# Hybrid token mixer with output projection and cross-attention to memory

A Trainium2 kernel in Tile, and a series of changes to it. Each change is traced through the code, then its result is given.

The kernel normalizes prompt and sample rows, projects them in three column chunks, and feeds a gated recurrence, an attention part and a pooling part into `C`, followed by an output projection with residual and cross-attention to memory. The F32 operands of `mm3` are split into a high and a low F32R tile, and `mm3` sums three products per contraction block in one PSUM bank. Python generators managed by `Sched` decide the order in which instructions are traced; `yield` of a name suspends a task until that name is in `sch.done`. Weight blocks stream through the two-slot tags `wraw`, `whi` and `wlo`, prefetched two blocks ahead on `SP`. The framework derives the semaphores from tracked tile accesses and gives each tile its slot at its first write.

## The inputs

The reference program's inputs, by name, type and shape:

~~~text
x_prompt: float32 [1, 1024, 1024]
x_sample: float32 [1, 64, 1024]
mem_prompt: float32 [1, 256, 1024]
cache_sb_k: float32 [1, 1, 128, 4, 64]
cache_sb_v: float32 [1, 1, 128, 4, 64]
state_hgrn: float32 [1, 1, 4, 128, 128]
state_pool: float32 [1, 1, 15, 256]
cache_mem_k: float32 [1, 1, 256, 4, 256]
cache_mem_v: float32 [1, 1, 256, 4, 256]
norm_mix_pre: float32 [1, 1024]
norm_mix_post: float32 [1, 1024]
w_in: float32 [1, 1024, 3584]
hgrn_lb_logits: float32 [1, 512]
hgrn_onorm_g: float32 [1, 512]
w_pool: float32 [1, 4, 64, 64]
pool_scale: float32 [1, 256]
w_out: float32 [1, 1024, 1024]
norm_x_pre: float32 [1, 1024]
norm_x_post: float32 [1, 1024]
norm_mem: float32 [1, 1024]
w_xq: float32 [1, 1024, 1024]
w_xk: float32 [1, 1024, 1024]
w_xv: float32 [1, 1024, 1024]
w_xo: float32 [1, 1024, 1024]
~~~

## The kernel

This version passes the check below. Parts that the changes do not touch are left out, as marked.

~~~python
from contextlib import ExitStack
import concourse.bass as bass
import concourse.tile as tile
from concourse import mybir
from concourse.masks import make_identity
from concourse._compat import with_exitstack
F32 = mybir.dt.float32
F32R = mybir.dt.float32r
BF16 = mybir.dt.bfloat16
AF = mybir.ActivationFunctionType
ALU = mybir.AluOpType
AX = mybir.AxisListType
P = 128
D = 1024
KT = D // P
SEQ = 1024
SMP = 64
T = SEQ + SMP
NT = 9
NMEM = 256
EPS = 1e-6
QSCALE = 128 ** -0.5
NEG = -1e30
PIECES = ((0, 3), (3, 6), (6, 8))
CHUNKS = ((0, 384), (384, 384), (768, 320))
URGENT = 1500
TABLE = {AF.Exp: 0, AF.Sigmoid: 2, AF.Ln: 5, AF.Silu: 18}
LEVELS = (64, 32, 16, 8, 4, 2)
FINE = (16, 8, 4, 2)
KEYS = SEQ + P + SMP
XT = 5
WARM = 14
COL = dict(aq=0, af=512, ai=1024, ag=1536, bq=2048, bk=2304, bv=2560, bg=2816, cu=3072, cg=3328)
def _rows(i):
    return P if i < 8 else SMP
class Sched:
    class Task:
        def __init__(self, gen, name, slack=0.0):
            self.gen, self.name, self.dep, self.wait = gen, name, {}, None
            self.slack = slack
    def __init__(self):
        self.t = dict(PE=0.0, ACT=0.0, DVE=0.0, POOL=0.0)
        self.tasks, self.cur, self.done = [], None, {}
    def op(self, eng, cost):
        d = self.cur.dep if self.cur is not None else {}
        start = max([self.t[eng]] + [v for e, v in d.items() if e != eng])
        self.t[eng] = start + cost
        d[eng] = start + cost
        return d[eng]
    def fresh(self, **dep):
        self.cur.dep = dict(dep)
    def spawn(self, gen, name, slack=0.0):
        t = Sched.Task(gen, name, slack)
        t.dep = dict(self.cur.dep) if self.cur is not None else {}
        self.tasks.insert(len(self.tasks) - 1 if self.tasks else 0, t)
    def ready(self, t):
        if t.wait is not None:
            if t.wait not in self.done:
                return None
            return max([self.done[t.wait]] + [v for e, v in t.dep.items() if e != "PE"]) + t.slack
        return max([0.0] + [v for e, v in t.dep.items() if e != "PE"]) + t.slack
    def run(self, main):
# ... lines 63 to 94 left out
):
    nc = tc.nc
    PE, ACT, DVE, POOL, SP = nc.tensor, nc.scalar, nc.vector, nc.gpsimd, nc.sync
    xp, xs = x_prompt[0], x_sample[0]
    def xrows(i):
        return xp[i * P:(i + 1) * P, :] if i < 8 else xs[:, :]
    def yrows(i):
        return y_prompt[0, i * P:(i + 1) * P, :] if i < 8 else y_sample[0]
    class TP:
        def __init__(self, name, side):
            self.cm = tc.tile_pool(name=name, bufs=1, side=side, reuse_waits="tile")
            self.p = self.cm.__enter__()
        def __call__(self, shape, dt, tag, bufs=1):
            return self.p.tile(shape, dt, tag=tag, name=tag, bufs=bufs)
        def close(self):
            self.cm.__exit__(None, None, None)
# ... lines 111 to 113 left out
    ps = ctx.enter_context(tc.tile_pool(name="ps", bufs=1, space=bass.MemoryType.PSUM))
    dram = ctx.enter_context(tc.tile_pool(name="scratch", bufs=1, space=bass.MemoryType.DRAM))
    x1d = dram.tile([T, D], F32, name="x1d")
    mkd = dram.tile([D, NMEM], F32, name="mkd")
    mvd = dram.tile([NMEM, D], F32, name="mvd")
    sch = Sched()
    cur = {}
    def ps_mm():
        return ps.tile([P, 512], F32, tag="mm", name="mm", bufs=3)
    def ps_tp():
        return ps.tile([P, 512], F32, tag="tp", name="tp", bufs=2)
    def ps_hg():
        return ps.tile([P, 512], F32, tag="hg", name="hg", bufs=3)
    def free(ap):
        n = 1
        for d in ap.shape[1:]:
            n *= d
        return n
    def mm(out, lhsT, rhs, start, stop, cost=None):
        n, m = free(rhs), free(lhsT)
        if cost is None:
            if lhsT.dtype == F32:
                cost = 0.04 if m <= 32 and n <= 32 else max(0.125 if m <= 64 else 0.22, n / 600.0)
            else:
                cost = max(0.113 if m > 64 else 0.06, n / 2400.0 + 0.005)
        sch.op("PE", cost)
        cur['PE'] = PE.matmul(out, lhsT=lhsT, rhs=rhs, start=start, stop=stop, skip_group_check=True)
    def tr(out, in_, n):
        sch.op("PE", 0.11)
        PE.transpose(out, in_, ident[:n, :n])
    def act(out, in_, func, **kw):
        t = TABLE.get(func)
        sw = 1.3 if t is not None and t != cur.get("table") else 0.0
        if t is not None:
            cur["table"] = t
        sch.op("ACT", 0.2 + sw + free(in_) / 1200.0)
        cur['ACT'] = ACT.activation(out, in_, func, **kw)
    def tt(out, a, b, op):
        sch.op("DVE", 0.07 + free(out) / 960.0)
        cur['DVE'] = DVE.tensor_tensor(out=out, in0=a, in1=b, op=op)
    def stt(out, a, s, b, op0, op1):
        sch.op("DVE", 0.07 + free(out) / 960.0)
        DVE.scalar_tensor_tensor(out=out, in0=a, scalar=s, in1=b, op0=op0, op1=op1)
    def tsc(out, a, s, op):
        sch.op("DVE", 0.07 + free(out) / 1920.0)
        DVE.tensor_scalar(out=out, in0=a, scalar1=s, scalar2=None, op0=op)
    def copy(out, a):
        sch.op("DVE", 0.07 + free(out) / 960.0)
        DVE.tensor_copy(out, a)
    def sub(out, a, b):
        tt(out, a, b, ALU.subtract)
    def urgent():
        return tc.high_priority(offset=URGENT)
    with tc.high_priority(offset=10 * URGENT):
# ... lines 168 to 228 left out
    C = keep([P, NT, KT, P], F32, "C")
    def load_gain(pool, src, tag="gain", bufs=1):
        t = pool([P, D], F32, tag, bufs)
        SP.dma_start(t, src[0:1, :].broadcast_to([P, D]))
        return t
    def wload(src):
        raw = wpool([P, KT, P], F32, "wraw", 2)
        SP.dma_start(raw, src)
        return raw
    def split(src, hi, lo):
        act(hi, src, AF.Copy)
        sub(lo, src, hi.bitcast(F32))
    def wblock(src, offset=None):
        save, sch.cur = sch.cur, Sched.Task(None, "w")
        with tc.high_priority(offset=URGENT if offset is None else offset):
            raw = wload(src)
            hi = wpool([P, KT, P], F32R, "whi", 2)
            lo = wpool([P, KT, P], F32R, "wlo", 2)
            split(raw, hi, lo)
        dep, sch.cur = sch.cur.dep, save
        return hi, lo, dict(dep)
    def small():
        return const([P, 8], F32, "small", 8)
    def warm(n):
        t, wz = ps_mm(), ones.bitcast(BF16)
        for _ in range(n):
            sch.op("PE", 0.2)
            cur['PE'] = PE.matmul(t[:, :256], lhsT=wz[:, :P], rhs=wz, start=True, stop=True, skip_group_check=True)
    def rstd_of(ms, n, w=1, more=None):
        r = small()
        sch.op("POOL", 0.6)
        if more is None:
            POOL.tensor_scalar(out=r[:n, :w], in0=ms, scalar1=EPS, scalar2=None, op0=ALU.add)
        else:
            POOL.tensor_scalar(out=r[:n, :w], in0=ms, scalar1=more, scalar2=EPS, op0=ALU.add, op1=ALU.add)
        POOL.tensor_tensor(out=r[:n, :w], in0=r[:n, :w], in1=mhalf[:n, :w], op=ALU.pow)
        return r
    def norm_rows(src, n, gain, hn, junk=None):
        ms = small()
        act((hn if junk is None else junk)[:n], src, AF.Square, scale=D ** -0.5, accum_out=ms[:n, 0:1])
        r = rstd_of(ms[:n, 0:1], n)
        stt(hn[:n], src, r[:n, 0:1], gain[:n], ALU.mult, ALU.mult)
    def transpose_split(hn, n, half, dhi, dlo, c0):
        pt = ps_tp().rearrange("p (k t) -> p k t", t=P)
        for k in range(4):
            kk = half * 4 + k
            tr(pt[:, k, :n], hn[:n, kk * P:(kk + 1) * P], n)
        ks = slice(half * 4, half * 4 + 4)
        split(pt[:, :, :n], dhi[:, ks, c0:c0 + n], dlo[:, ks, c0:c0 + n])
    def mm3(out, ops, every=0):
        n, cnt = len(ops), 0
        for i, (ahi, alo, bhi, blo) in enumerate(ops):
            mm(out, ahi, bhi, i == 0, False)
            mm(out, ahi, blo, False, False)
            mm(out, alo, bhi, False, i == n - 1)
            cnt += 3
            if every and cnt >= every and i < n - 1:
                cnt = 0
                yield None
    def run(gen):
        for _ in gen:
            pass
    def c_parts(t0, n):
        full = n // P
        out = [(t0 // P, 0, full, P)]
        if n % P:
            out.append((t0 // P + full, full * P, 1, n % P))
        return out
    def hgrn(h, st, hp, hgc):
# ... lines 298 to 304 left out
        def prep(gi):
# ... lines 306 to 308 left out
            def g(tag, bufs=1):
                return hp([P, 512], F32, tag, bufs)[:, :width]
            G = g("G", 2)
            sch.op("DVE", 0.07 + width / 480.0)
            DVE.tensor_tensor_scan(G, reset[:, :width], lf, 0.0, ALU.mult, ALU.add)
            M = g("M")
            sub(M, lk, G)
            Gc = G.rearrange("p (c t) -> p c t", t=csz)
            E = {}
# ... lines 318 to 346 left out
        def pause(us):
            sch.cur.dep["EV"] = sch.t["PE"] + us
            yield None
        def pe1(gi):
# ... lines 351 to 354 left out
            AT = hp([P, 4, P], F32, "AT", 1)
            for c0 in range(0, nch, 2):
                cn = min(2, nch - c0)
                pB = ps_hg()[:, :384].rearrange("p (c l t) -> p c l t", l=6, t=32)
                for c in range(cn):
                    o = (c0 + c) * csz
                    for li, b in enumerate(FINE):
                        for i in range(nq):
                            sl = slice(o + 32 * i, o + 32 * i + 32)
                            mm(pB[32 * i:32 * i + 32, c, li, :], E[b][:, sl], E[b][:, sl], True, True)
                    for i in range(nq):
                        sl = slice(o + 32 * i, o + 32 * i + 32)
                        mm(pB[32 * i:32 * i + 32, c, 4:6, :], k[:, sl], qf[:, :, sl], True, True)
                    yield from pause(0.9)
                msk = hp([P, 2, 6, 32], F32, "msk")
                tt(msk[:csz, :cn].rearrange("p c l t -> p c (l t)"),
# ... lines 371 to 380 left out
            for c in range(nch):
                o = c * csz
                if csz == P:
                    mm(pA[0:64, c, 64:128], E[64][:, o:o + 64], E[64][:, o + 64:o + 128], True, True)
                for s in range(0, csz, 64):
                    mm(pA[s:s + 32, c, s + 32:s + 64], E[32][:, o + s:o + s + 32], E[32][:, o + s + 32:o + s + 64],
                       True, True)
            if csz == P:
# ... lines 389 to 397 left out
        def pe2a(gi, S):
# ... lines 399 to 402 left out
            for c in range(nch):
                mm(pS[:, c, :], x["Kt"][:csz, c * P:(c + 1) * P], V[:csz, v0 + c, :], True, True)
            x["S"] = [S]
            for c in range(nch):
# ... lines 407 to 411 left out
                S = Sn
                x["S"].append(S)
        def pe2b(gi):
# ... lines 415 to 419 left out
            for c in range(nch):
                o, S = c * csz, x["S"][c]
                mm(pO[:csz, c, :], AT[:csz, c, :csz], V[:csz, v0 + c, :], True, S is None)
                if S is not None:
                    mm(pO[:csz, c, :], Qh[:, o:o + csz], S, False, True)
            o_sb = hp([P, 4, P], F32, "o_sb", 1)
            ms = small()
# ... lines 427 to 432 left out
        def pe3(gi):
            t0, width, csz, v0 = groups[gi]
            nch = width // csz
            o_sb = ctxs[gi]["o"]
            pT = ps_tp().rearrange("p (c t) -> p c t", t=P)
            for c in range(nch):
                tr(pT[:, c, :csz], o_sb[:csz, c, :], csz)
            i0 = t0 // P
            cs = C[:, i0:i0 + nch, h, :csz]
            stt(cs, pT[:, :nch, :csz], onorm[:, h:h + 1], cs, ALU.mult, ALU.mult)
        prep(0)
        yield None
        yield from pe1(0)
        prep(1)
        yield None
        pe2a(0, None)
        yield None
        pe2b(0)
        yield from pe1(1)
        prep(2)
        yield None
# ... lines 454 to 457 left out
        pe2b(1)
        SP.dma_start(p_hgrn[0, 0, h], ctxs[1]["S"][-1])
        yield from pe1(2)
        yield None
        pe3(1)
        pe2a(2, S0)
        yield None
        pe2b(2)
        SP.dma_start(s_hgrn[0, 0, h], ctxs[2]["S"][-1])
        yield None
        pe3(2)
    def sb_all(ops, pool):
        units = []
        for pair in range(2):
            for i in range(NT):
# ... lines 473 to 475 left out
                ps_ = [(lo, W)] if lo == 0 else [(lo, W), (0, lo)]
                for pi, (s0, s1) in enumerate(ps_):
                    units.append(dict(pair=pair, i=i, base=base, s0=s0, n=s1 - s0, first=pi == 0,
                                      last=pi == len(ps_) - 1, prev=[None, None]))
        for a, b in zip(units[:-1], units[1:]):
            b["before"] = a
        def scores(u):
# ... lines 483 to 486 left out
            qs = slice(i * P, i * P + nq)
            ks = slice(u["base"] + u["s0"], u["base"] + u["s0"] + n)
            for pi, (q, k) in enumerate(((qh, kh), (qh, kl), (ql, kh))):
                for e in range(2):
                    own = slice(64 * e, 64 * e + 64)
                    mm(zs[e][:nq, :n], q[own, qs], k[own, ks], pi == 0, pi == 2 and not u["first"])
            if u["first"]:
                for z in zs:
                    mm(z[:nq, n - nq:n], cur["masks"][0][:nq, :nq], cur["masks"][1][:nq, :nq], False, True)
            for e, z in enumerate(zs):
                s = pool([P, 512], F32, "sm", 7)
                m = pool([P, 512], F32, "sm", 7)
# ... lines 499 to 527 left out
        def values(u):
# ... lines 529 to 533 left out
            for c in range(npc):
                for e in range(2):
                    own = slice(64 * e, 64 * e + 64)
                    first, last = u["first"] and c == 0, u["last"] and c == npc - 1
                    if i < 8:
                        mm(po[own, :nq], vb[:, u["s0"] // P + c, own], u["wT"][e][:, c, :], first, last, 0.147)
                    elif c == 0:
                        mm(po[own, :nq], cv[:, own], u["wT"][e][:, 0, :nq], first, last, 0.1)
                    else:
                        mm(po[own, :nq], vb[:SMP, 8, own], u["wT"][e][:SMP, 1, :nq], first, last, 0.1)
            if u["last"]:
                cs = C[:, i, 4 + u["pair"], :nq]
# ... lines 546 to 548 left out
        for k in range(nu + 2):
            if k < nu:
                if units[k]["pair"] == 1 and units[k - 1]["pair"] == 0:
                    yield "bv1"
                ready = dict(sch.cur.dep)
# ... lines 554 to 558 left out
            yield None
    def proj(wb, c, hT, every=6):
        t0, n = CHUNKS[c]
        o = ps_mm()
        hhi, hlo = hT[c]
        yield from mm3(o[:, :n], [(wb[0][:, k], wb[1][:, k], hhi[:, k, :n], hlo[:, k, :n]) for k in range(KT)], every)
        cur["o"] = o
    def gate_out(o, k, t0, n):
        for (i0, off, cnt, w) in c_parts(t0, n):
            act(C[:, i0:i0 + cnt, k, :w], o[:, off:off + cnt * w].rearrange("p (i t) -> p i t", t=w), AF.Silu)
    def token_major(src, dst):
        for i0 in range(0, NT, 4):
            pt = ps_tp().rearrange("p (c t) -> p c t", t=P)
            cn = min(NT, i0 + 4) - i0
            n = _rows(i0)
            for i in range(i0, i0 + cn):
                tr(pt[:n, i - i0, :], src[:, i * P:i * P + n], P)
            act(dst[:n, i0:i0 + cn, :], pt[:n, :cn, :], AF.Copy)
    def main():
        big = TP("hT", "left")
        hT = [(big([P, KT, n], F32R, f"hhi{c}"), big([P, KT, n], F32R, f"hlo{c}")) for c, (_, n) in enumerate(CHUNKS)]
        pool = TP("start", "right")
        names = [("mk", i) for i in range(KT)] + [("cu", 0), ("cu", 1)] + [("mv", i) for i in range(KT)]
        for h in range(4):
            names += [("af", h), ("aq", h), ("ai", h), ("ag", h)]
        names += [("cg", 0), ("cg", 1), ("bg", 0), ("bg", 1)]
        names += [("bq", 0), ("bk", 0), ("bv", 0), ("bq", 1), ("bk", 1), ("bv", 1)]
        wq, first = {}, []
        def prefetch(i):
            if i < len(names):
                kind, j = names[i]
                src = w_xk[j] if kind == "mk" else w_xv[j] if kind == "mv" else w_in[COL[kind] // P + j]
                if i < 2:
                    wq[i] = [wpool([P, KT, P], F32, "wraw", 2), wpool([P, KT, P], F32R, "whi", 2),
                             wpool([P, KT, P], F32R, "wlo", 2), {}]
                    first.append(wq[i])
                    for ks in (slice(0, 4), slice(4, 8)):
                        SP.dma_start(wq[i][0][:, ks], src[:, ks])
                else:
                    wq[i] = wblock(src)
        xts = {}
        tiles = [("mem", i) for i in range(2)] + [("x", i) for i in range(NT)]
        def load_tile(ti):
            if ti < len(tiles):
                kind, i = tiles[ti]
                xts[ti] = pool([P, D], F32, "xt", XT)
                n = P if kind == "mem" else _rows(i)
                SP.dma_start(xts[ti][:n], mem_prompt[0, i * P:(i + 1) * P, :] if kind == "mem" else xrows(i))
        def prep_all():
            sch.fresh()
            gT = pool([P, KT], F32, "gT")
            def mem_T(i, half):
                pt = ps_tp().rearrange("p (k t) -> p k t", t=P)
                for k in range(4):
                    kk = half * 4 + k
                    tr(pt[:, k], xts[i][:, kk * P:(kk + 1) * P], P)
                return pt
            with urgent(), tc.manual_schedule(engines={PE.engine, ACT.engine, DVE.engine}):
                warm(WARM)
                pg = ps_hg()
                for k in range(KT):
                    mm(pg[:, k:k + 1], gmrow[:, k * P:(k + 1) * P], ones[0:1, 0:1], True, True)
                copy(gT, pg[:, :KT])
                warm(2)
                pts = [mem_T(0, 0), mem_T(0, 1)]
                for half in range(2):
                    for k in range(4):
                        kk = half * 4 + k
                        act(mhi[:, kk, 0:P], pts[half][:, k], AF.Copy, scale=gT[:, kk:kk + 1])
                        stt(mlo[:, kk, 0:P], pts[half][:, k], gT[:, kk:kk + 1], mhi[:, kk, 0:P].bitcast(F32),
                            ALU.mult, ALU.subtract)
                warm(4)
                pts = [mem_T(1, 0), mem_T(1, 1)]
                warm(12)
                xgs = []
                for half in range(2):
                    ks = slice(half * 4, half * 4 + 4)
                    xg = g1.rearrange("p (k t) -> p k t", t=P)[:, ks]
                    tt(xg, pts[half], gT[:, ks].unsqueeze(2).broadcast_to([P, 4, P]), ALU.mult)
                    xgs.append(xg)
                wraw, whi, wlo, _ = first[0]
                act(whi[:, 0:4], wraw[:, 0:4], AF.Copy)
                for half in range(2):
                    ks = slice(half * 4, half * 4 + 4)
                    act(mhi[:, ks, P:NMEM], xgs[half], AF.Copy)
                    sub(mlo[:, ks, P:NMEM], xgs[half], mhi[:, ks, P:NMEM].bitcast(F32))
                    if half == 0:
                        act(whi[:, 4:8], wraw[:, 4:8], AF.Copy)
                        sub(wlo[:, 0:4], wraw[:, 0:4], whi[:, 0:4].bitcast(F32))
                sub(wlo[:, 4:8], wraw[:, 4:8], whi[:, 4:8].bitcast(F32))
                last = [cur["PE"], cur["ACT"], cur["DVE"]]
            def behind():
                st = ExitStack()
                for ins in last:
                    st.enter_context(tc.issue_after(ins.ins))
                return st
            cur["behind"] = behind
            sch.done["mem"] = max(sch.cur.dep.values())
            yield None
            with urgent(), behind():
                split(*first[1][:3])
                first[1][3].update(sch.cur.dep)
                pr = ps_tp()
                for i in range(2):
                    ms = small()
                    act(pool([P, D], BF16, "junk", 1), xts[i], AF.Square, scale=D ** -0.5, accum_out=ms[:, 0:1])
                    load_tile(i + XT)
                    r = rstd_of(ms[:, 0:1], P)
                    dg = pool([P, P], F32, "dg", 2)
                    tsc(dg, ident, r[:, 0:1], ALU.mult)
                    mm(pr[:, i * P:(i + 1) * P], ones, dg, True, True)
                act(rbm, pr[:, :NMEM], AF.Copy)
            sch.done["rbm"] = max(sch.cur.dep.values())
            with behind():
                for hf in range(2):
                    cs = slice(hf * 512, hf * 512 + 512)
                    pg = ps_hg()
                    mm(pg, ones[32:33, :], g1row[:, cs], True, True)
                    act(g1[:, cs], pg, AF.Copy)
            yield None
            for ti, (kind, i) in list(enumerate(tiles))[2:]:
                sch.fresh()
                n = _rows(i)
                x = xts[ti]
                with behind():
                    norm_rows(x[:n], n, g1, x, pool([P, D], BF16, "junk", 1))
                yield None
                for half in range(2):
# ... lines 687 to 690 left out
                yield None
        mhi = pool([P, KT, NMEM], F32R, "mhi")
        mlo = pool([P, KT, NMEM], F32R, "mlo")
        rbm = pool([P, NMEM], F32, "rbm")
        g1 = pool([P, D], F32, "g1")
        rows = pool([33, D], F32, "rows")
        gmrow, g1row = rows[0:1], rows[32:33]
        with tc.high_priority(offset=10 * URGENT):
            ACT.dma_start(gmrow, norm_mem)
            ACT.dma_start(g1row, norm_mix_pre)
# ... lines 701 to 712 left out
        def pooled(j, u):
            invw, invcnt, wpl, pscale = cur["pool"]
            for (c0, dst) in ((pad + SEQ - 15, p_pool), (so + SMP - 15, s_pool)):
                SP.dma_start(dst[j * P:(j + 1) * P, :], u[:, c0:c0 + 15])
            s1 = pool([P, tot], F32, "s1", 1)
            s2 = pool([P, tot], F32, "s2", 1)
# ... lines 719 to 721 left out
            shift = 2
            nlev = 2 * j + 1
            for lev in range(nlev):
                lo += shift
                if lev == nlev - 1:
                    tt(b[64:P, lo:], a[64:P, lo:], a[64:P, lo - shift:tot - shift], ALU.add)
                    copy(b[0:64, lo:], a[0:64, lo:])
                else:
                    tt(b[:, lo:], a[:, lo:], a[:, lo - shift:tot - shift], ALU.add)
                a, b = b, a
                shift *= 2
            stt(b[:, 0:SEQ], a[:, pad:pad + SEQ], invw[:, j:j + 1], u[:, pad:pad + SEQ], ALU.mult, ALU.subtract)
            tt(b[:, 0:16], a[:, pad:pad + 16], invcnt[:, j, :], ALU.mult)
            sub(b[:, 0:16], b[:, 0:16], u[:, pad:pad + 16])
            stt(b[:, SEQ:T], a[:, so:so + SMP], invw[:, j:j + 1], u[:, so:so + SMP], ALU.mult, ALU.subtract)
            yield None
            for (t0, n) in CHUNKS:
                y = ps_hg()
                mm(y[:, :n], wpl[:, j, :], b[:, t0:t0 + n], True, True)
                for (i0, off, cnt, w) in c_parts(t0, n):
                    tsc(C[:, i0:i0 + cnt, 6 + j, :w],
                        y[:, off:off + cnt * w].rearrange("p (i t) -> p i t", t=w), pscale[:, j:j + 1], ALU.mult)
        def pool_all():
            yield from pooled(0, us[0])
            yield from pooled(1, us[1])
        st, sbops = {}, {}
        for bi, (kind, j) in enumerate(names):
            if (kind, j) == ("cu", 0):
                wbs = [wq.pop(bi), wq.pop(bi + 1)]
                for c, (t0, n) in enumerate(CHUNKS):
                    n1 = min(n, SEQ - t0)
                    for j in range(2):
                        sch.fresh(**wbs[j][2])
                        yield ("x", c)
                        yield from proj(wbs[j], c, hT)
                        with urgent():
                            copy(us[j][:, pad + t0:pad + t0 + n1], cur["o"][:, :n1])
                            if n1 < n:
                                copy(us[j][:, so:so + SMP], cur["o"][:, n1:n])
                    if c == 1:
                        prefetch(bi + 2)
                        prefetch(bi + 3)
                sch.spawn(pool_all(), "pool1")
            if kind == "cu":
                continue
            if bi < 2:
                yield ("mem", "rbm")[bi]
            wb = wq.pop(bi)[-3:]
            prefetch(bi + 2)
            if bi == 2:
                with cur["behind"]():
                    late_constants()
                for j2 in range(2):
                    u = pool([P, tot], F32, "u", 2)
                    DVE.memset(u[:, 0:pad], 0.0)
                    DVE.memset(u[:, pad + SEQ:pad + SEQ + 1], 0.0)
                    POOL.dma_start(u[:, so - 15:so], state_pool[j2 * P:(j2 + 1) * P, :])
                    us.append(u)
            sch.fresh(**wb[2])
            yield None
            if kind in ("mk", "mv"):
                if kind == "mv" and j >= 2:
                    yield f"mv{j - 2}"
                o = ps_mm()
                if bi == 0:
                    for pi, (w, m) in enumerate(((wb[0], mhi), (wb[0], mlo), (wb[1], mhi))):
                        for k in range(KT):
                            mm(o[:, :NMEM], w[:, k], m[:, k, :], pi == 0 and k == 0, pi == 2 and k == KT - 1)
                        yield None
                else:
                    yield from mm3(o[:, :NMEM], [(wb[0][:, k], wb[1][:, k], mhi[:, k, :], mlo[:, k, :])
                                                 for k in range(KT)], 6)
                rs = slice(j * P, (j + 1) * P)
                raw = pool([P, NMEM], F32, "mraw", 2)
                yield "rbm"
                with urgent():
                    tt(raw, o[:, :NMEM], rbm, ALU.mult)
                if kind == "mk":
                    POOL.dma_start(p_mem_k[rs, :], raw)
                    POOL.dma_start(mkd[rs, :], raw)
                else:
                    def mv_out(raw, rs):
                        yield None
                        pt = ps_tp().rearrange("p (c t) -> p c t", t=P)
                        for mt in range(2):
                            tr(pt[:, mt, :], raw[:, mt * P:(mt + 1) * P], P)
                        tm = pool([P, 2, P], F32, "mtm", 2)
                        act(tm, pt[:, 0:2, :], AF.Copy)
                        POOL.dma_start(p_mem_v[0, 0].rearrange("(i p) h d -> p i (h d)", p=P)[:, :, rs], tm)
                        POOL.dma_start(mvd[:, rs].rearrange("(i p) c -> p i c", p=P), tm)
                    sch.spawn(mv_out(raw, rs), f"mv{j}")
                if (kind, j) == ("mv", KT - 1):
                    yield "prep"
                    yield "pool1"
                    yield "mv7"
                    pool.close()
                    pool = TP("hgrn", "right")
                continue
            if kind == "af":
                if j >= 2:
                    yield f"hgrn{j - 2}"
                L = pool([P, T], F32, "L", 2)
                fl = pool([P, T], F32, "fl", 2)
            elif kind == "aq":
                q = pool([P, T], F32, "q", 2)
            elif kind == "ai":
                if j >= 1:
                    yield f"v{j - 1}"
                vT = pool([P, T], F32, "vT", 1)
                V = pool([P, NT, P], F32, "V", 1)
            elif kind == "bq":
                qh = pool([P, T], F32R, "qh", 2)
                ql = pool([P, T], F32R, "ql", 2)
            elif kind == "bk":
                kh = pool([P, KEYS], F32R, "kh", 2)
                kl = pool([P, KEYS], F32R, "kl", 2)
                ck = pool([P, P], F32, "ck", 1)
                SP.dma_start(ck, cache_sb_k[j * P:(j + 1) * P, :])
                split(ck, kh[:, SEQ:SEQ + P], kl[:, SEQ:SEQ + P])
                kr = pool([P, T], F32, "kr", 1)
            elif kind == "bv":
                vr = pool([P, T], F32, "kr", 1)
            elif kind == "cg":
                yield f"hgrn{1 + j}"
                tg = pool([P, T], F32, "L", 2)
            for c, (t0, n) in enumerate(CHUNKS):
                sch.fresh(**wb[2])
                yield ("x", c)
                sch.fresh(**wb[2])
                yield from proj(wb, c, hT)
                o = cur["o"]
                n1 = min(n, SEQ - t0)
                with urgent():
                    if kind == "af":
                        act(L[:, t0:t0 + n], o[:, :n], AF.Abs)
# ... lines 857 to 888 left out
                def v_tm(vT, V, j):
                    yield None
                    if j >= 1:
                        yield f"hgrn{j - 1}"
                    token_major(vT, V)
# ... lines 894 to 896 left out
            elif kind == "ag":
                sch.done[("ag", j)] = max(sch.cur.dep.values())
            elif kind == "bg" and j == 1:
                yield "hgrn3"
                pool.close()
# ... lines 902 to 904 left out
            elif kind == "bk":
                SP.dma_start(p_sb_k[j * P:(j + 1) * P, :], kr[:, 0:SEQ])
                SP.dma_start(s_sb_k[j * P:(j + 1) * P, :], kr[:, SEQ:T])
                st["bk"] = (kh, kl)
            elif kind == "bv":
                vb = pool([P, NT, P], F32, "vb", 2)
                cv = pool([P, P], F32, "cv", 2)
                SP.dma_start(cv, cache_sb_v[0, 0, :, 2 * j:2 * j + 2, :])
                def bv_tm(vr, vb, j, ops):
                    yield None
                    token_major(vr, vb)
                    cs = slice(j * P, (j + 1) * P)
                    SP.dma_start(p_sb_v[0, 0].rearrange("(i p) h d -> p i (h d)", p=P)[:, :, cs], vb[:, 0:8, :])
                    SP.dma_start(s_sb_v[0, 0].rearrange("p h d -> p (h d)")[:, cs], vb[0:SMP, 8, :])
                sbops[j] = (st["bq"], st["bk"], vb, cv)
                sch.spawn(bv_tm(vr, vb, j, sbops[j]), f"bv{j}")
                if j == 0:
                    def sb_task(pool):
                        yield "bv0"
                        yield from sb_all(sbops, pool)
                    sch.spawn(sb_task(pool), "sb")
        big.close()
        big = TP("wout", "left")
        def load_wide(src, tiles, blocks):
            save, sch.cur = sch.cur, Sched.Task(None, "w")
            hi, lo = tiles
            for i, cb in enumerate(blocks):
                with urgent():
                    raw = wload(src[cb])
                    cs = slice(i * P, (i + 1) * P)
                    act(hi[:, :, cs], raw, AF.Copy)
                    sub(lo[:, :, cs], raw, hi[:, :, cs].bitcast(F32))
            dep, sch.cur = dict(sch.cur.dep), save
            return dep
        wo, wdeps = [], []
        for c, (b0, b1) in enumerate(PIECES):
            pair = [big([P, KT, (b1 - b0) * P], F32R, f"wo{x}{c}") for x in ("hi", "lo")]
            wdeps.append(load_wide(w_out, pair, range(b0, b1)))
            wo.append((slice(b0 * P, b1 * P), *pair))
        g2 = load_gain(big, norm_mix_post)
        h2 = {}
        def open_h2():
            pool.close()
            h2["pool"] = h2p = TP("h2T", "right")
            h2["hT"] = [(h2p([P, KT, n], F32R, f"hhi{c}"), h2p([P, KT, n], F32R, f"hlo{c}"))
                        for c, (_, n) in enumerate(CHUNKS)]
            g3 = load_gain(h2p, norm_x_pre)
            def prep_h2(hT):
                for i in range(NT):
                    n = _rows(i)
                    sch.fresh()
                    yield ("x1", i)
                    hn = wpool([P, D], F32, "wraw", 2)
                    norm_rows(C[:n, i].rearrange("p k t -> p (k t)"), n, g3, hn)
                    yield None
                    for half in range(2):
                        transpose_split(hn, n, half, hT[i // 3][0], hT[i // 3][1], (i % 3) * P)
                    if i % 3 == 2:
                        sch.done[("h2", i // 3)] = max(sch.cur.dep.values())
            sch.spawn(prep_h2(h2["hT"]), "h2", 2.0)
        def side(i, res):
            n = _rows(i)
            with urgent():
                ahi = wpool([P, KT, P], F32R, "whi", 2)
                alo = wpool([P, KT, P], F32R, "wlo", 2) if n == P else ahi[:, :, n:]
                split(C[:, i, :, :n], ahi[:, :, :n], alo)
                SP.dma_start(C[:n, i].rearrange("p k t -> p (k t)"), res)
            return ahi, alo, dict(sch.cur.dep)
        def wide(i, sd, w, wdeps, bank):
            ahi, alo, dep = sd
            pp = []
            for (cs, whi, wlo), wd in zip(w, wdeps):
# ... lines 977 to 981 left out
                if i < 8:
                    yield from mm3(p[:, :wn], [(ahi[:, k], alo[:, k], whi[:, k, :wn], wlo[:, k, :wn])
                                               for k in range(KT)], 6)
                else:
                    for k in range(KT):
                        mm(p[:, :wn], ahi[:, k], whi[:, k, :wn], k == 0, False)
                        mm(p[:, :wn], ahi[:, k], wlo[:, k, :wn], False, k == KT - 1)
                        if k % 3 == 2:
                            yield None
                pp.append((cs, p[:, :wn]))
            cur["pp"] = pp
        def wide_norm(i, pp, gain):
# ... lines 994 to 997 left out
            u = t if n == P else wpool([P, D], F32, "wraw", 2)
            for pi, (cs, p) in enumerate(pp):
                if n < P:
                    act(u[:n, cs], p[n:2 * n], AF.Copy)
                    tt(u[:n, cs], p[:n], u[:n, cs], ALU.add)
                    p = u[:, cs]
                act(t[:n, cs], p[:n], AF.Square, scale=D ** -0.5, accum_out=ms[:n, pi:pi + 1])
                tt(t[:n, cs], p[:n], gain[:n, cs], ALU.mult)
                if 0 < pi < len(pp) - 1:
                    sch.op("POOL", 0.2)
                    POOL.tensor_tensor(out=ms[:n, 0:1], in0=ms[:n, 0:1], in1=ms[:n, pi:pi + 1], op=ALU.add)
            r = rstd_of(ms[:n, 0:1], n, more=ms[:n, pi:pi + 1])
            for cs, p in pp:
                stt(x[:, cs], t[:n, cs], r[:n, 0:1], x[:, cs], ALU.mult, ALU.add)
            return x
        xw = {}
        for i in range(NT):
# ... lines 1015 to 1018 left out
            if i == NT - 1:
                xw[0] = wblock(w_xq[0])
            yield from wide(i, sd, wo, wdeps, ps_mm if i < 8 else ps_hg)
            if i == NT - 1:
                xw[1] = wblock(w_xq[1])
            with urgent():
                x = wide_norm(i, cur["pp"], g2)
            SP.dma_start(x1d[i * P:i * P + _rows(i), :], x)
            sch.done[("x1", i)] = max(sch.cur.dep.values())
            if not h2 and "sb" in sch.done:
                open_h2()
        if not h2:
# ... lines 1031 to 1035 left out
        def softmax_rows(sc, n):
            mx = small()
            sch.op("DVE", 0.07 + 256 / 960.0)
            DVE.tensor_reduce(out=mx[:n, 0:1], in_=sc, axis=AX.X, op=ALU.max, negate=True)
            e = xq([P, NMEM], F32, "e", 4)
            act(e[:n], sc, AF.Exp, bias=mx[:n, 0:1], accum_out=mx[:n, 1:2])
            sch.op("DVE", 0.07)
            DVE.reciprocal(mx[:n, 2:3], mx[:n, 1:2])
            tsc(e[:n], e[:n], mx[:n, 2:3], ALU.mult)
            return e
        def cross(h, c, qhi, qlo, qs, kv):
# ... lines 1047 to 1050 left out
            for i in range(n1 // P):
                sc = ps_hg()
                ts_ = slice(i * P, (i + 1) * P)
                run(mm3(sc[:, :NMEM], [(qhi[:, dt, ts_], qlo[:, dt, ts_], KTh[:, dt, :], KTl[:, dt, :])
                                       for dt in range(2)]))
                es.append((softmax_rows(sc[:, :NMEM], P), P))
            if n1 < n:
                sc = ps_hg()
                for dt in range(2):
                    mm(sc[:SMP, :NMEM], qs[:, dt, :], KTs[:, dt, :], dt == 0, dt == 1)
                es.append((softmax_rows(sc[:SMP, :NMEM], SMP), SMP))
            yield None
            pts = [ps_tp(), ps_tp()]
            for i, (e, w) in enumerate(es):
                for mt in range(2):
                    tr(pts[mt][:, i * P:i * P + w], e[:w, mt * P:(mt + 1) * P], w)
# ... lines 1067 to 1076 left out
            for dt in range(2):
                o = ps_hg()
                cs = slice(dt * P, dt * P + P)
                run(mm3(o[:, :n1], [(Vh[:, mt, cs], Vl[:, mt, cs], PTh[:, mt, :n1], PTl[:, mt, :n1])
                                    for mt in range(2)]))
                if n1 < n:
# ... lines 1083 to 1152 left out
_INS = ['x_prompt', 'x_sample', 'mem_prompt', 'cache_sb_k', 'cache_sb_v', 'state_hgrn', 'state_pool',
        'cache_mem_k', 'cache_mem_v', 'norm_mix_pre', 'norm_mix_post', 'w_in', 'hgrn_onorm_g',
        'w_pool', 'pool_scale', 'w_out', 'norm_x_pre', 'norm_x_post', 'norm_mem', 'w_xq', 'w_xk', 'w_xv', 'w_xo']
_OUTS = [((1, 1024, 1024), 'float32'), ((1, 64, 1024), 'float32'),
# ... lines 1157 to 1175 left out
def lay_out(i, a):
    import numpy as np
    if i in (2, 8):
        a = a.T.reshape(1, 1, a.shape[1], 4, 64)
    elif i in (5, 11):
        a = a.T.reshape(1, 1, 15, 256)
    elif i == 6:
        a = a.T.reshape(1, 1, NMEM, 4, 256)
    return np.ascontiguousarray(a)
def kernel(**inputs):
# ... lines 1186 to 1192 left out
    for name in _INS:
        a = lay_in(name, _np.asarray(inputs[name]))
        arrays[f"in_{name}_dram"] = a
        args.append(nc.dram_tensor(f"in_{name}_dram", a.shape, _mybir.dt.from_np(a.dtype), kind="ExternalInput").ap())
    for i, (shape, dtype) in enumerate(_OUTS):
        dt = _mybir.dt.from_np(_np.dtype(dtype))
        args.append(nc.dram_tensor(f"out_{i}_dram", shape, dt, kind="ExternalOutput").ap())
# ... lines 1200 to 1204 left out
~~~

## The check

Each version is built for the chip and then run in the instruction-level simulator with its race detector on. The run must end, and the outputs must be finite and agree with the reference within bounds. A version can fail by a data race (a PSUM bank conflict among them), a semaphore race, a deadlock, NaN or inf, wrong values, a read of memory that it has not written, or a refusal by the build. The simulator fills memory that was never written with NaN and refuses most reads of bytes that still belong to an earlier tile. Tile gives a tile its slot at its first write; tiles of one tag take their slots in the order in which the code first writes them, while other ready work may be reordered; a deadlock over slots is found when the kernel is built.

## Change 1, to the kernel above

~~~diff
--- before.py
+++ after.py
@@ -629,7 +629,7 @@
                             ALU.mult, ALU.subtract)
                 warm(4)
                 pts = [mem_T(1, 0), mem_T(1, 1)]
-                warm(12)
+                warm(8)
                 xgs = []
                 for half in range(2):
                     ks = slice(half * 4, half * 4 + 4)
@@ -797,8 +797,8 @@
                 with urgent():
                     tt(raw, o[:, :NMEM], rbm, ALU.mult)
                 if kind == "mk":
-                    POOL.dma_start(p_mem_k[rs, :], raw)
-                    POOL.dma_start(mkd[rs, :], raw)
+                    SP.dma_start(p_mem_k[rs, :], raw)
+                    SP.dma_start(mkd[rs, :], raw)
                 else:
                     def mv_out(raw, rs):
                         yield None
@@ -807,8 +807,8 @@
                             tr(pt[:, mt, :], raw[:, mt * P:(mt + 1) * P], P)
                         tm = pool([P, 2, P], F32, "mtm", 2)
                         act(tm, pt[:, 0:2, :], AF.Copy)
-                        POOL.dma_start(p_mem_v[0, 0].rearrange("(i p) h d -> p i (h d)", p=P)[:, :, rs], tm)
-                        POOL.dma_start(mvd[:, rs].rearrange("(i p) c -> p i c", p=P), tm)
+                        SP.dma_start(p_mem_v[0, 0].rearrange("(i p) h d -> p i (h d)", p=P)[:, :, rs], tm)
+                        SP.dma_start(mvd[:, rs].rearrange("(i p) c -> p i c", p=P), tm)
                     sch.spawn(mv_out(raw, rs), f"mv{j}")
                 if (kind, j) == ("mv", KT - 1):
                     yield "prep"
~~~

The change cuts the second long `warm` run from 12 to 8 matmuls and issues the stores of `raw` and `tm` from `SP` instead of `POOL`. Two things are to be checked: whether the in-order `SP` queue can serve these stores and the `wraw` loads without a cycle over `wraw`, `mraw` and `mtm` slots, and whether later reads of `mkd` and `mvd` wait for the moved stores.

Each moved store reads one `raw` or `tm` tile and takes no SBUF slot of its own. `mraw` has 2 slots, so a block reuses the slot of the block two before it. That block's two stores are traced already, or its transposes in `mv_out` are, because `yield f"mv{j - 2}"` precedes the product. The same yield puts both stores of the `tm` two back ahead of the next use of its `mtm` slot.

`prefetch(bi + 2)` needs the `wraw` slot of block `bi`, freed by that block's split. For blocks 0 and 1, `yield ("mem", "rbm")[bi]` has that split traced first. The split of block `bi + 2` needs slots freed by the matmuls of block `bi`. Every wait reaches an earlier block, and a load without a slot is not ready work, so it holds back no ready store.

`mkd` and `mvd` are `dram.tile` tiles, so a read of them waits for the store's completion, whichever engine issued it. The copies are F32 to F32, with no cast. The `warm` matmuls write a tile that nobody reads.

Verdict: it passes the check.

Result: the version passed the check.

## Change 2, on top of change 1

~~~diff
--- before.py
+++ after.py
@@ -783,14 +783,8 @@
                 if kind == "mv" and j >= 2:
                     yield f"mv{j - 2}"
                 o = ps_mm()
-                if bi == 0:
-                    for pi, (w, m) in enumerate(((wb[0], mhi), (wb[0], mlo), (wb[1], mhi))):
-                        for k in range(KT):
-                            mm(o[:, :NMEM], w[:, k], m[:, k, :], pi == 0 and k == 0, pi == 2 and k == KT - 1)
-                        yield None
-                else:
-                    yield from mm3(o[:, :NMEM], [(wb[0][:, k], wb[1][:, k], mhi[:, k, :], mlo[:, k, :])
-                                                 for k in range(KT)], 6)
+                yield from mm3(o[:, :NMEM], [(wb[0][:, k], wb[1][:, k], mhi[:, k, :], mlo[:, k, :])
+                                             for k in range(KT)], 6)
                 rs = slice(j * P, (j + 1) * P)
                 raw = pool([P, NMEM], F32, "mraw", 2)
                 yield "rbm"
~~~

The change drops the separate three-pass loop for the first `mk` block and runs that block through `mm3`, interleaving the three products per `k`. Two things are to be checked: whether the accumulation in `o` still has exactly one `start`, on its first matmul, with nothing clearing it across yields, and whether `wlo` and `mlo` of that block are written before the earlier reads by `mm3`.

`mm3` receives `KT` = 8 tuples and issues 24 matmuls into `o`. Its `start` is `i == 0` in the `ahi, bhi` call and `False` in the other two, so it is set once, on the first matmul. With `every` = 6 it yields after `i` = 1, 3 and 5. `o` is 512 F32 columns, 2048 bytes, and the PSUM tags take 3 + 2 + 3 = 8 banks. `o` keeps its slot until `tt(raw, o[:, :NMEM], rbm, ALU.mult)`. The Trainium skill's PSUM page says that a first matmul clears written-bits in its own 2 KiB bank only, so work traced during the yields clears nothing in `o`.

Block 0 passes `yield ("mem", "rbm")[bi]` before `wq.pop(bi)`. `sch.done["mem"]` is set after the block that writes `whi` and `wlo` in the slices `0:4` and `4:8`, and `mhi` and `mlo` in columns `0:P` and `P:NMEM`. The second matmul reads `mlo` and the third reads `wlo`; both are traced after these writers and wait for them. The products are the same three per `k`, summed in another order.

Verdict: it passes the check.

Result: the version passed the check.

## Change 3, on top of change 2

~~~diff
--- before.py
+++ after.py
@@ -764,8 +764,6 @@
                 sch.spawn(pool_all(), "pool1")
             if kind == "cu":
                 continue
-            if bi < 2:
-                yield ("mem", "rbm")[bi]
             wb = wq.pop(bi)[-3:]
             prefetch(bi + 2)
             if bi == 2:
@@ -782,6 +780,8 @@
             if kind in ("mk", "mv"):
                 if kind == "mv" and j >= 2:
                     yield f"mv{j - 2}"
+                if (kind, j) == ("mk", 0):
+                    yield "mem"
                 o = ps_mm()
                 yield from mm3(o[:, :NMEM], [(wb[0][:, k], wb[1][:, k], mhi[:, k, :], mlo[:, k, :])
                                              for k in range(KT)], 6)
~~~

The change removes the `"mem"` and `"rbm"` yields ahead of `wq.pop` and `prefetch`, and waits for `"mem"` just before the first `mk` product. Two things are to be checked: whether `prefetch(2)` can get `wraw`, `whi` and `wlo` slots given where `prep_all` first writes `first[0]` and `first[1]`, and whether the second `mk` block's matmuls follow the `split` of `first[1]`.

`prep_all` is a generator, traced only while `main` is suspended. At `bi == 0` no yield now stands ahead of `prefetch(bi + 2)`, so `wblock` for block 2 is traced first. `prefetch(0)` and `prefetch(1)` loaded both `wraw` tiles, 2 of 2 slots, but wrote no `whi` or `wlo`. Those writes stand in `prep_all`, as `act(whi[:, 0:4], wraw[:, 0:4], AF.Copy)` and `split(*first[1][:3])`. The code order of first writes in tag `whi` is therefore block 2, block 0, block 1.

Block 2's `SP.dma_start(raw, src)` needs a `wraw` slot. Block 0's slot is freed only after its `act` and `sub` readers. Its `act` must wait until block 2's `hi` has been written, and that write reads the `raw` that is not loaded. Block 1 stands third in the tag and cannot free the other slot either. The circle closes with no `whi` slot taken.

The second place holds: `yield "rbm"` in block 0 follows its product, and `sch.done["rbm"]` is set after `split(*first[1][:3])`. The deadlock over `wraw` remains.

Verdict: it deadlocks.

Result: the version deadlocked.

~~~text
DeadlockException: Deadlock detected!
Tile wraw_166 (needed by I-167, InstDMACopy from kernel.py::236) is waiting for a slot of tag 'wraw' (without tag= or offset=, a tile's tag is its name) of pool 'wpool' (bufs=2); all of that tag's slots are held by wraw_150, wraw_157.
Tile xt_270 (needed by I-271, InstDMACopy from kernel.py::606) is waiting for a slot of tag 'xt' (without tag= or offset=, a tile's tag is its name) of pool 'start' (bufs=5); all of that tag's slots are held by xt_146, xt_148, xt_155, xt_162, xt_164.
If the tiles on a line above must be live at the same time, raise bufs= for their tag or give some of them another tag.
  line 1194, in kernel: with _tile.TileContext(nc) as tc:
~~~

## Change 4, on top of change 2

~~~diff
--- before.py
+++ after.py
@@ -633,7 +633,7 @@
                 xgs = []
                 for half in range(2):
                     ks = slice(half * 4, half * 4 + 4)
-                    xg = g1.rearrange("p (k t) -> p k t", t=P)[:, ks]
+                    xg = pool([P, 4, P], F32, "xg", 2)
                     tt(xg, pts[half], gT[:, ks].unsqueeze(2).broadcast_to([P, 4, P]), ALU.mult)
                     xgs.append(xg)
                 wraw, whi, wlo, _ = first[0]
@@ -764,8 +764,6 @@
                 sch.spawn(pool_all(), "pool1")
             if kind == "cu":
                 continue
-            if bi < 2:
-                yield ("mem", "rbm")[bi]
             wb = wq.pop(bi)[-3:]
             prefetch(bi + 2)
             if bi == 2:
@@ -782,6 +780,8 @@
             if kind in ("mk", "mv"):
                 if kind == "mv" and j >= 2:
                     yield f"mv{j - 2}"
+                if (kind, j) == ("mk", 0):
+                    yield "mem"
                 o = ps_mm()
                 yield from mm3(o[:, :NMEM], [(wb[0][:, k], wb[1][:, k], mhi[:, k, :], mlo[:, k, :])
                                              for k in range(KT)], 6)
~~~

The change gives `xg` its own two-buffer tag instead of a view of `g1`, and moves the `"mem"` wait behind `prefetch`, dropping the early `"rbm"` wait. Two things are to be checked: whether the two `xg` tiles fit the `"start"` pool and stay held through their readers, and whether the first writes of `whi` and `wlo`, as traced by `prefetch` and `prep_all`, allow every slot to be released.

Each `xg` takes 2048 bytes per partition, and the tag has 2 slots for exactly two tiles. `xgs` is read by one `act` and one `sub` per half, and no third `xg` asks for a slot. No wait over `xg` slots arises here.

`prep_all` is a generator and runs only while `main` is suspended. With the early yield gone, block 0 reaches `prefetch(bi + 2)` first, so `split(raw, hi, lo)` of block 2 makes the first writes of the tags `whi` and `wlo`. `first[0]` comes second through `act(whi[:, 0:4], wraw[:, 0:4], AF.Copy)`, and `first[1]` third. The two `wraw` slots were filled earlier, by the loads of blocks 0 and 1.

The load of block 2 waits for a `wraw` slot. Block 0 gives its slot up after the readers that write its `whi` and `wlo`. Those must follow block 2's first write of `whi`, and that write waits for block 2's load. Block 1, later still in the tag, holds the second slot. With 2 of 2 `wraw` slots held and 0 of 2 `whi` slots taken, the build deadlocks.

Verdict: it deadlocks.

Result: the version deadlocked.

~~~text
DeadlockException: Deadlock detected!
Tile wraw_166 (needed by I-167, InstDMACopy from kernel.py::236) is waiting for a slot of tag 'wraw' (without tag= or offset=, a tile's tag is its name) of pool 'wpool' (bufs=2); all of that tag's slots are held by wraw_150, wraw_157.
Tile xt_272 (needed by I-273, InstDMACopy from kernel.py::606) is waiting for a slot of tag 'xt' (without tag= or offset=, a tile's tag is its name) of pool 'start' (bufs=5); all of that tag's slots are held by xt_146, xt_148, xt_155, xt_162, xt_164.
If the tiles on a line above must be live at the same time, raise bufs= for their tag or give some of them another tag.
  line 1194, in kernel: with _tile.TileContext(nc) as tc:
~~~

## Change 5, on top of change 2

~~~diff
--- before.py
+++ after.py
@@ -613,7 +613,7 @@
                     kk = half * 4 + k
                     tr(pt[:, k], xts[i][:, kk * P:(kk + 1) * P], P)
                 return pt
-            with urgent(), tc.manual_schedule(engines={PE.engine, ACT.engine, DVE.engine}):
+            with urgent():
                 warm(WARM)
                 pg = ps_hg()
                 for k in range(KT):
@@ -764,8 +764,6 @@
                 sch.spawn(pool_all(), "pool1")
             if kind == "cu":
                 continue
-            if bi < 2:
-                yield ("mem", "rbm")[bi]
             wb = wq.pop(bi)[-3:]
             prefetch(bi + 2)
             if bi == 2:
@@ -782,6 +780,8 @@
             if kind in ("mk", "mv"):
                 if kind == "mv" and j >= 2:
                     yield f"mv{j - 2}"
+                if (kind, j) == ("mk", 0):
+                    yield "mem"
                 o = ps_mm()
                 yield from mm3(o[:, :NMEM], [(wb[0][:, k], wb[1][:, k], mhi[:, k, :], mlo[:, k, :])
                                              for k in range(KT)], 6)
~~~

The change takes `tc.manual_schedule` off the opening block of `prep_all`, and moves the `"mem"` wait behind `prefetch`, dropping the early `"rbm"` wait. Two things are to be checked: whether the first-write order of `wraw`, `whi` and `wlo` across `prefetch(2)` and `prep_all` leaves no cycle over slots, and whether the `issue_after` edges from `last` stay consistent with the order the scheduler may now choose.

Without the early yield, `main` runs `prefetch(bi + 2)` at `bi == 0` before it suspends, and the generator `prep_all` is traced only afterwards. Both `wraw` slots hold blocks 0 and 1. The first write of `whi` in the code is then block 2's `act(hi, src, AF.Copy)`, ahead of `act(whi[:, 0:4], wraw[:, 0:4], AF.Copy)` for block 0 and `split(*first[1][:3])`. Block 2's load waits for block 0's `wraw` slot. Block 0's readers wait for block 2's first write of `whi`, which waits for that load. Free ordering of ready work does not help, since the order of first writes in a tag is fixed.

`issue_after` adds edges from later traced instructions to an earlier one on the same engine, so these edges form no circle. `cur["ACT"]` is the second `act(mhi[:, ks, P:NMEM], xgs[half], AF.Copy)`, which can run. `cur["DVE"]` is `sub(wlo[:, 4:8], wraw[:, 4:8], whi[:, 4:8].bitcast(F32))`, which is caught in the circle. The `stt` in `norm_rows` stays behind it, so the `xt` tiles of the `x` rows stay held as well. The build deadlocks.

Verdict: it deadlocks.

Result: the version deadlocked.

~~~text
DeadlockException: Deadlock detected!
Tile wraw_166 (needed by I-167, InstDMACopy from kernel.py::236) is waiting for a slot of tag 'wraw' (without tag= or offset=, a tile's tag is its name) of pool 'wpool' (bufs=2); all of that tag's slots are held by wraw_150, wraw_157.
Tile xt_362 (needed by I-363, InstDMACopy from kernel.py::606) is waiting for a slot of tag 'xt' (without tag= or offset=, a tile's tag is its name) of pool 'start' (bufs=5); all of that tag's slots are held by xt_155, xt_162, xt_164, xt_267, xt_278.
If the tiles on a line above must be live at the same time, raise bufs= for their tag or give some of them another tag.
  line 1194, in kernel: with _tile.TileContext(nc) as tc:
~~~
